# A change to a kernel

A Trainium2 kernel in Tile. Each change is traced through the code before it is run; then its result is given, and at the end why.

## The inputs

From the reference program:

~~~python
D_MODEL = 1024
BATCH = 1
SEQ = 512
DEPTH = 1
PLE_DIM = 256
D_MIX = D_MODEL
D_SSM = D_MIX // 2
SSM_GROUP = 16
N_SSM_GROUPS = D_SSM // SSM_GROUP
SSM_STATE = 64
D_SGU = D_MIX - D_SSM
SGU_CHUNK = 128
N_SGU_HEADS = 4
SGU_HEAD_DIM = D_SGU // N_SGU_HEADS
D_IN = D_SSM + 2 * D_SGU
PEER_HEADS = 8
PEER_NKEYS = 128
PEER_NEXPERTS = PEER_NKEYS * PEER_NKEYS
PEER_TOPK = 16
PEER_HALF = 128
PEER_QDIM = 2 * PEER_HALF
PEER_BLOCK = 128
EPS = 1e-6
kernel_name = "hymba_s5_sgu_peer_block"
_first_inputs = setup_inputs
_narrow_inputs = setup_inputs
~~~

The reference program's inputs, by name, type and shape:

~~~text
x: float32 [1, 512, 1024]
p: float32 [1, 1, 512, 256]
ln_mix_g: float32 [1, 1024]
w_in: float32 [1, 1024, 1536]
s5_a_re: float32 [1, 32, 64]
s5_a_im: float32 [1, 32, 64]
s5_log_dt: float32 [1, 32]
s5_b_re: float32 [1, 32, 64, 16]
s5_b_im: float32 [1, 32, 64, 16]
s5_c_re: float32 [1, 32, 16, 64]
s5_c_im: float32 [1, 32, 16, 64]
s5_d: float32 [1, 512]
glu_w: float32 [1, 512, 512]
glu_b: float32 [1, 512]
sgu_ln_g: float32 [1, 512]
sgu_ln_b: float32 [1, 512]
sgu_ws: float32 [1, 4, 128, 128]
sgu_b: float32 [1, 4, 128]
out_norm_ssm: float32 [1, 512]
out_norm_sgu: float32 [1, 512]
w_out: float32 [1, 1024, 1024]
ln_ffn_g: float32 [1, 1024]
peer_wq: float32 [1, 1024, 2048]
peer_keys: float32 [1, 8, 2, 128, 128]
peer_u: float32 [1, 16384, 1024]
peer_v: float32 [1, 16384, 1024]
ple_norm_g: float32 [1, 1024]
ple_w_gate: float32 [1, 1024, 1024]
ple_w_proj: float32 [1, 256, 1024]
final_g: float32 [1024]
~~~

## The kernel

This version passes the check below. Parts that the changes do not touch are left out, as marked.

~~~python
import math
from contextlib import ExitStack
import concourse.bass as bass
import concourse.tile as tile
from concourse import mybir
from concourse.masks import make_identity
from concourse._compat import with_exitstack
F32 = mybir.dt.float32
F32R = mybir.dt.float32r
BF16 = mybir.dt.bfloat16
I32 = mybir.dt.int32
U32 = mybir.dt.uint32
AF = mybir.ActivationFunctionType
ALU = mybir.AluOpType
AX = mybir.AxisListType
PSUM = bass.MemoryType.PSUM
P = 128
D = 1024
T = 512
NT = T // P
ND = D // P
DS = 512
NF = DS // P
NPAIR = 16
L = 4
NJ = T // L
H = 8
K = 16
NK = 128
EPS = 1e-6
NEG = -3.0e38
MAGIC = 12582912.0
CHAIN0 = 44
NS = 128
TD = T - NS
TC = 32
NDC = TD // TC
RG = 4
NAHEAD = 34
AHEAD = 32
HB = 4
NSC = 12
WB = 3
W8 = 4
BACK = "VVVV"
SCE = "GVVV"
XSE = "VVAV"
RENG = "VVVV"
UEV = "AAAA"
LNE = "VVVG"
WENG = "VGGGVGGGGGGG"
OA = 3
OB = 3
OHE = ("PAVV", "PAVV", "PAVV", "PAVV", "PAVV", "PPVV")
GBEG = 3
GEND = 8
WGE = "VVVVV"
SEND = 6
NEXT = 0
VPRE = 16
PARTS = 4
PRE0 = 10
PRE = 24
PREX = 1
PREY = 1
COLS = {}
# ... lines 67 to 71 left out
NCOL = _o
ROWS = {"ln_g": (0, 512), "ln_b": (512, 512), "ffn": (1024, 1024), "fin": (2048, 1024)}
NROW = 3072
NCAND = 16 + 7 * 8 + 8
class Interleaved:
    def __init__(self, eng):
        self.eng, self.queue = eng, []
    def __getattr__(self, name):
        f = getattr(self.eng, name)
        def issue(*a, **k):
            r = f(*a, **k)
            self.pump(1)
            return r
        return issue
    def pump(self, n=None):
        while self.queue and n != 0:
            self.queue.pop(0)()
            n = None if n is None else n - 1
class Deferred:
    def __init__(self, eng):
        self.eng, self.ops = eng, []
    def __getattr__(self, name):
        f = getattr(self.eng, name)
        return lambda *a, **k: self.ops.append(lambda: f(*a, **k))
    def take(self):
        ops, self.ops = self.ops, []
        return ops
def merged(*lists):
    out = []
    lists = [list(x) for x in lists]
    while any(lists):
        for x in lists:
            if x:
                out.append(x.pop(0))
    return out
@with_exitstack
def tile_hybrid_block(ctx: ExitStack, tc: tile.TileContext, x, p_t, cols_d, rows_d, w_in, s5_b, s5_c, glu_w, ws_t,
                      w_out, wq, keys_t, uv, ut, ple_wg, ple_wp, out, dbg=None):
    nc = tc.nc
    V, S, G, PE = Interleaved(nc.vector), nc.scalar, nc.gpsimd, nc.tensor
    def dump(name, ap):
        if dbg is not None and name in dbg:
            nc.sync.dma_start(dbg[name], ap)
    base = ctx.enter_context(tc.tile_pool(name="base", bufs=1))
    ident = base.tile([P, P], F32, name="ident")
    make_identity(nc, ident)
    cols = base.tile([P, NCOL], F32, name="cols")
    nc.sync.dma_start(cols, cols_d)
    mhalf = base.tile([P, 16], F32, name="mhalf")
    G.memset(mhalf, -0.5)
    ones = base.tile([P, 2], F32, name="ones")
    G.memset(ones, 1.0)
    def col(name, j=0, n=1):
        o, _ = COLS[name]
        return cols[:, o + j:o + j + n]
    def row_tile(pool, name, t=None):
        o, n = ROWS[name]
        if t is None:
            t = pool.tile([P, n], F32, name="row_" + name)
        nc.sync.dma_start(t, bass.AP(tensor=rows_d.tensor, offset=rows_d.offset + o, ap=[[0, P], [1, n]]))
        return t
    small = ctx.enter_context(tc.tile_pool(name="small", bufs=4))
    psums = ExitStack()
    psa, psb = (psums.enter_context(tc.tile_pool(name=n, bufs=4, space=PSUM)) for n in ("psa", "psb"))
    ps = psb
    def pst(name, pool=None):
        return (pool or ps).tile([P, 512], F32, name=name, tag="ps")
    def rstd_of(ss, n, inv):
        r = small.tile([P, n], F32, name="rstd", tag=f"rstd{n}")
        G.tensor_scalar(r, ss, inv, EPS, op0=ALU.mult, op1=ALU.add)
        G.tensor_tensor(r, r, mhalf[:, :n], op=ALU.pow)
        return r
    def mm3(o, lhs, rhs, start, stop):
        (lh, ll), (rh, rl) = lhs, rhs
        PE.matmul(o, lh, rh, start=start, stop=False)
        PE.matmul(o, lh, rl, start=False, stop=False)
        PE.matmul(o, ll, rh, start=False, stop=stop)
    def split_sb(hi, lo, src, eng=None):
        S.copy(hi, src)
        (eng or V).tensor_tensor(lo, src, hi.bitcast(F32), op=ALU.subtract)
    def split_scaled(hi, lo, src, scale):
        S.activation(hi, src, AF.Copy, scale=scale)
        V.scalar_tensor_tensor(lo, src, scale, hi.bitcast(F32), op0=ALU.mult, op1=ALU.subtract)
    def w_load(src, nk, n):
        w = stage.tile([P, nk, n], F32, name="wstage", tag="wstage")
        nc.sync.dma_start(w, src.rearrange("(a p) n -> p a n", p=P))
        return w
    def w_split(w, pool, name, eng, tag=None, bufs=1):
        nk, n = w.shape[1], w.shape[2]
        hi = pool.tile([P, nk, n], F32R, name=name + "h", tag=(tag or name) + "h", bufs=bufs)
        lo = pool.tile([P, nk, n], F32R, name=name + "l", tag=(tag or name) + "l", bufs=bufs)
        split_sb(hi, lo, w, eng)
        return [(hi[:, a, :], lo[:, a, :]) for a in range(nk)]
    def cmul(e, o_re, o_im, ar, ai, br, bi, t1):
        e.tensor_tensor(t1, ai, bi, op=ALU.mult)
        e.tensor_tensor(o_re, ar, br, op=ALU.mult)
        e.tensor_tensor(o_re, o_re, t1, op=ALU.subtract)
        e.tensor_tensor(t1, ai, br, op=ALU.mult)
        e.tensor_tensor(o_im, ar, bi, op=ALU.mult)
        e.tensor_tensor(o_im, o_im, t1, op=ALU.add)
    dpool = ctx.enter_context(tc.tile_pool(name="dram", bufs=1, space=bass.MemoryType.DRAM))
    hsb = base.tile([P, NT, D], F32, name="hsb")
    front = ExitStack()
    fp = front.enter_context(tc.tile_pool(name="front", bufs=1))
    stage = front.enter_context(tc.tile_pool(name="stage", bufs=3))
    s5 = ExitStack()
    sp = s5.enter_context(tc.tile_pool(name="s5", bufs=1, side="right"))
    fw = s5.enter_context(tc.tile_pool(name="fw", bufs=2, side="right"))
    win = ExitStack()
    wp = win.enter_context(tc.tile_pool(name="win", bufs=1))
    wt = win.enter_context(tc.tile_pool(name="wint", bufs=WB))
    ysT = [fp.tile([P, T], F32, name=f"ysT{f}") for f in range(NF)]
    gu_ = fp.tile([P, NT, 512], F32, name="gu")
    gu = [gu_[:, i, :] for i in range(NT)]
    gv = [fp.tile([P, 512], F32, name=f"gv{i}") for i in range(NT)]
    u4 = sp.tile([P, NPAIR, NJ], F32, name="u4")
    for i in range(NT):
        nc.sync.dma_start(hsb[:, i, :], x[i * P:(i + 1) * P, :])
    b_pad = sp.tile([P, 2, NPAIR, 32], F32, name="b_pad")
    c_pad = sp.tile([P, 2, NPAIR, 32], F32, name="c_pad")
    nc.sync.dma_start(b_pad, s5_b)
    nc.sync.dma_start(c_pad, s5_c)
    def w_part(off, c):
        st = w_load(w_in[2 * c * P:(2 * c + 2) * P, off:off + 512], 2, 512)
        return w_split(st, wt, "win", V if WENG[4 * (off // 512) + c] == "V" else G, bufs=WB)
    xss = small.tile([P, NT], F32, name="xss")
# ... lines 198 to 205 left out
    def transpose_split(pool, tiles, gain, name, dest=None):
        n = tiles[0].shape[-1] // P
        res = []
        for c in range(n):
            pt = pst("ptr")
            for i in range(NT):
                PE.transpose(pt[:, i * P:(i + 1) * P], tiles[i][:, c * P:(c + 1) * P], ident)
            if dest:
                hi, lo = dest[c]
            else:
                hi, lo = (pool.tile([P, T], F32R, name=f"{name}{z}{c}") for z in "hl")
            split_scaled(hi, lo, pt, col(gain, c))
            res.append((hi, lo))
        return res
# ... lines 220 to 230 left out
                e = S.copy if UEV[q] == "A" else V.tensor_copy
                e(u4[32 * t:32 * t + 32, f * 4 + q, :], pz[f][32 * q:32 * q + 32, t:T:L])
    pjd = dpool.tile([NT, P, D], F32, name="pjd")
# ... lines 234 to 248 left out
    W = V
    cnt = [0]
    def pt16(name=None):
        cnt[0] += 1
        return sp.tile(pq, F32, name=name or f"s5p{cnt[0]}")
    def g_ts(o, i, s1, s2, op0, op1=None):
        if op1 is None:
            W.tensor_scalar(o, i, s1, None, op0=op0)
        else:
            W.tensor_scalar(o, i, s1, s2, op0=op0, op1=op1)
    def g_tt(o, a, b, op):
        W.tensor_tensor(o, a, b, op=op)
    LN2H, LN2L = 0.693359375, -2.12194440e-4
    def round_(o, i):
        g_ts(o, i, MAGIC, None, ALU.add)
        g_ts(o, o, MAGIC, None, ALU.subtract)
    def exp16(src, name):
        xx, n, r, q = (sp.tile(pq, F32, name=f"e{z}", tag=f"e{z}") for z in "xnrq")
# ... lines 267 to 276 left out
        ni = sp.tile(pq, I32, name="eni", tag="eni")
# ... lines 278 to 306 left out
    qc, qs = pt16(), pt16()
# ... lines 308 to 310 left out
    W.scalar_tensor_tensor(qs, qm, 1.0, t2, op0=ALU.is_equal, op1=ALU.subtract)
    e1c, e1s = pt16(), pt16()
    cmul(W, e1c, e1s, qc, qs, cr, sr, t1)
    pwr = sp.tile([P, NPAIR, L], F32, name="pwr")
    pwi = sp.tile([P, NPAIR, L], F32, name="pwi")
# ... lines 316 to 323 left out
    t3, t4_ = pt16(), pt16()
    def csquare(src):
        o = (pt16(), pt16())
        cmul(W, o[0], o[1], *src, *src, t3)
        g_tt(t3, o[0], o[0], ALU.mult)
        g_tt(t4_, o[1], o[1], ALU.mult)
        g_tt(t3, t3, t4_, ALU.add)
        g_ts(t3, t3, -0.5, 1.5, ALU.mult, ALU.add)
        g_tt(o[0], o[0], t3, ALU.mult)
        g_tt(o[1], o[1], t3, ALU.mult)
        return o
# ... lines 335 to 351 left out
    nci = sp.tile([P, NPAIR, 32], F32, name="nci")
    G.tensor_scalar(nci, c_pad[:, 1], -1.0, None, op0=ALU.mult)
    prr, pri = (sp.tile([P, NPAIR, L - 1], F32, name=f"pr{z}") for z in "ri")
# ... lines 355 to 357 left out
    RR, QQ, WW, TT, PV, GG, HH = {}, {}, {}, {}, {}, {}, {}
    def s5_r(g, e):
        g4 = slice(4 * g, 4 * g + 4)
        rr, ri = (fw.tile([P, 4, L, 32], F32, name=f"rr{z}", bufs=2) for z in "ri")
        t3 = fw.tile([P, 4, L - 1, 32], F32, name="t3")
        one = lambda a: a[:, g4, None].to_broadcast([P, 4, 32])
        cmul(e, rr[:, :, 3, :], ri[:, :, 3, :], one(co_re), one(co_im), b_pad[:, 0, g4, :], b_pad[:, 1, g4, :],
             t3[:, :, 0, :])
        shp = [P, 4, L - 1, 32]
        cmul(e, rr[:, :, 0:3, :], ri[:, :, 0:3, :], prr[:, g4, :, None].to_broadcast(shp),
             pri[:, g4, :, None].to_broadcast(shp), rr[:, :, 3:4, :].to_broadcast(shp),
             ri[:, :, 3:4, :].to_broadcast(shp), t3)
        RR[g] = rr, ri
    def s5_q(g):
        g4 = slice(4 * g, 4 * g + 4)
        qr, nqi = (fw.tile([P, 4, L, 32], F32, name=f"q{z}") for z in "ri")
        tq = fw.tile([P, 4, L, 32], F32, name="tq", bufs=1)
        a_r, a_i = (a[:, g4, :, None].to_broadcast([P, 4, L, 32]) for a in (pwr, pwi))
        c_r, c_i = (a[:, g4, None, :].to_broadcast([P, 4, L, 32]) for a in (c_pad[:, 0], nci))
        G.tensor_tensor(tq, a_i, c_i, op=ALU.mult)
        G.tensor_tensor(qr, a_r, c_r, op=ALU.mult)
        G.tensor_tensor(qr, qr, tq, op=ALU.add)
        G.tensor_tensor(tq, a_i, c_r, op=ALU.mult)
        G.tensor_tensor(nqi, a_r, c_i, op=ALU.mult)
        G.tensor_tensor(nqi, nqi, tq, op=ALU.subtract)
        QQ[g] = qr, nqi
    def s5_par(g):
        rr, ri = RR.pop(g)
        flat = lambda a: a.rearrange("p t c -> p (t c)")
        t4 = fw.tile([P, 4, L, 32], F32, name="t4")
# ... lines 388 to 393 left out
        w4 = [fw.tile([P, 4, P], F32, name=f"w4{z}") for z in "ri"]
        for z, src in enumerate((rr, ri)):
# ... lines 396 to 408 left out
    def s5_pv(g):
        w4 = WW.pop(g)
        pv = [pst("pv") for _ in range(2)]
        for z in range(2):
            for q in range(4):
                PE.matmul(pv[z][:, q * P:(q + 1) * P], w4[z][:, q, :], u4[:, 4 * g + q, :], start=True, stop=True)
        PV[g] = [a.rearrange("p (q j) -> p q j", q=4) for a in pv]
    def s5_scan(g):
# ... lines 417 to 419 left out
        dre, dim_, tm = (fw.tile([P, 4, NJ], F32, name=f"sc{z}", bufs=1) for z in range(3))
        gre, gim = (fw.tile([P, 4, NJ], F32, name=f"sg{z}", bufs=2) for z in range(2))
# ... lines 422 to 436 left out
    def s5_back(g, e):
        gre, gim = GG.pop(g)
        hre, him = (fw.tile([P, 4, NJ], F32, name=f"hs{z}", bufs=1) for z in range(2))
        tm2 = fw.tile([P, 4, NJ], F32, name="tm2", bufs=1)
        cmul(V if e == "V" else G, hre, him, rc[:, 4 * g:4 * g + 4, :], rs[:, 4 * g:4 * g + 4, :], gre, gim, tm2)
        HH[g] = hre, him
    def s5_out(g):
        (qr, nqi), t4, (hre, him) = QQ.pop(g), TT.pop(g), HH.pop(g)
        flat = lambda a: a.rearrange("p t c -> p (t c)")
        py = pst("py")
        for q in range(4):
            o = py[:, q * P:(q + 1) * P]
            PE.matmul(o, flat(t4[:, q]), u4[:, 4 * g + q, :], start=True, stop=False)
            PE.matmul(o, flat(qr[:, q]), hre[:, q, :], start=False, stop=False)
            PE.matmul(o, flat(nqi[:, q]), him[:, q, :], start=False, stop=True)
        for q in range(4):
            for t in range(L):
                S.activation(ysT[g][32 * q:32 * q + 32, t:T:L], py[32 * t:32 * t + 32, q * P:(q + 1) * P], AF.Gelu)
    rc = sp.tile([P, NPAIR, NJ], F32, name="rc")
    rs = sp.tile([P, NPAIR, NJ], F32, name="rs")
# ... lines 457 to 462 left out
    while n < NJ:
        en = es.pop(0)
        tt = fw.tile([P, NPAIR, NJ // 2], F32, name="tt", bufs=1)
# ... lines 466 to 494 left out
    rp_ = late.enter_context(tc.tile_pool(name="late", bufs=1, side="right"))
# ... lines 496 to 498 left out
    for f in range(NF):
        hi = rp_.tile([P, T], F32R, name=f"ysh{f}")
        lo = rp_.tile([P, T], F32R, name=f"ysl{f}")
# ... lines 502 to 504 left out
    for fo in range(NF):
        pg = pst("pg")
# ... lines 507 to 509 left out
        sg = rp_.tile([P, T], F32, name="sg", bufs=2)
        S.activation(sg, pg, AF.Sigmoid, bias=col("glu_b", fo))
        V.tensor_tensor(ysT[fo], ysT[fo], sg, op=ALU.mult)
        hi = rp_.tile([P, T], F32R, name=f"mixh{fo}")
        lo = rp_.tile([P, T], F32R, name=f"mixl{fo}")
        split_scaled(hi, lo, ysT[fo], col("on_ssm", fo))
        mixs.append((hi, lo))
        S.activation(ysT[fo], ysT[fo], AF.Square)
    wo = [w_split(w_load(w_out[c * P:(c + 1) * P, :], 1, D), rp_, f"wos{c}", G if c % 2 else V)[0] for c in range(NF)]
    prs = pst("prs")
    for i in range(NT):
        for f in range(NF):
            PE.matmul(prs[:, 2 * i:2 * i + 2], ysT[f][:, i * P:(i + 1) * P], ones, start=f == 0, stop=f == NF - 1)
    rss = small.tile([P, 2 * NT], F32, name="rss")
    V.tensor_copy(rss, prs[:, 0:2 * NT])
    rss = rstd_of(rss, 2 * NT, 1.0 / DS)
    def out_mm(mix, wo, i, o):
        po = pst("po", psa)
        for c in range(NF):
            mh, ml = mix[c]
            wh, wl = wo[c]
            mm3(po, (mh[:, i * P:(i + 1) * P], ml[:, i * P:(i + 1) * P]),
                (wh[:, o * 512:(o + 1) * 512], wl[:, o * 512:(o + 1) * 512]), c == 0, c == NF - 1)
        return po
    for i in range(NT):
        for o in range(2):
            hs = hsb[:, i, o * 512:(o + 1) * 512]
            V.scalar_tensor_tensor(hs, out_mm(mixs, wo, i, o), rss[:, 2 * i:2 * i + 1], hs, op0=ALU.mult, op1=ALU.add)
    mid = ExitStack()
    mp = mid.enter_context(tc.tile_pool(name="mid", bufs=1))
    mw = mid.enter_context(tc.tile_pool(name="midw", bufs=1))
    def wo_part(c):
        return w_split(w_load(w_out[c * P:(c + 1) * P, :], 1, D), mp, "w8", G if c % 2 else V, bufs=W8)[0]
    ln_g, ln_b = row_tile(mp, "ln_g"), row_tile(mp, "ln_b")
    wsm = mp.tile([P, NF, P], F32, name="wsm")
    nc.sync.dma_start(wsm, ws_t)
    for h in range(NF):
        G.affine_select(wsm[:, h, :], wsm[:, h, :], pattern=[[1, P]], compare_op=ALU.is_ge, fill=0.0, base=0,
                        channel_multiplier=-1)
    def norm_v(i):
        st = small.tile([P, NF, 6], F32, name="bnst")
        mv = small.tile([P, NF, 2], F32, name="bnmv")
# ... lines 552 to 554 left out
        r = small.tile([P, NF], F32, name="lnr")
        G.tensor_scalar(r, mv[:, :, 1], 1.0, EPS, op0=ALU.mult, op1=ALU.add)
        G.tensor_tensor(r, r, mhalf[:, :NF], op=ALU.pow)
        for h in range(NF):
            sl = slice(h * P, (h + 1) * P)
            V.tensor_scalar(gv[i][:, sl], gv[i][:, sl], mv[:, h, 0:1], r[:, h:h + 1], op0=ALU.subtract, op1=ALU.mult)
        (V if LNE[i] == "V" else G).tensor_tensor(gv[i], gv[i], ln_g, op=ALU.mult)
        G.tensor_tensor(gv[i], gv[i], ln_b, op=ALU.add)
    def mix_v(i):
        pm = pst("pm")
        for h in range(NF):
            PE.matmul(pm[:, h * P:(h + 1) * P], wsm[:, h, :], gv[i][:, h * P:(h + 1) * P], start=True, stop=True)
        for h in range(NF):
            sl = slice(h * P, (h + 1) * P)
            V.scalar_tensor_tensor(gu[i][:, sl], pm[:, sl], col("bs", h), gu[i][:, sl], op0=ALU.add, op1=ALU.mult)
        ss = small.tile([P, 1], F32, name="ssg")
        S.activation(gv[i], gu[i], AF.Square, accum_out=ss)
        V.tensor_scalar(gu[i], gu[i], rstd_of(ss, 1, 1.0 / DS), None, op0=ALU.mult)
# ... lines 573 to 577 left out
    hss = small.tile([P, NT], F32, name="hss")
    hr_ = []
    for i in range(NT):
# ... lines 581 to 583 left out
        S.activation(gu_.rearrange("p (z a) n -> p z (a n)", z=2)[:, i % 2], hsb[:, i, :], AF.Square,
                     accum_out=hss[:, i:i + 1])
        hr_.append(rstd_of(hss[:, i:i + 1], 1, 1.0 / D))
    late.close()
    mid.close()
    front.close()
    psums.close()
    ps = ctx.enter_context(tc.tile_pool(name="ps", bufs=6, space=PSUM))
    ps2 = ctx.enter_context(tc.tile_pool(name="ps2", bufs=2, space=PSUM))
    dump("h", hsb)
    ctx.enter_context(tc.manual_schedule())
    peer = ExitStack()
    pp = peer.enter_context(tc.tile_pool(name="peer", bufs=1))
    idx = pp.tile([P, H * K], I32, name="idx")
    gates = [pp.tile([P, H * K], F32, name="gate0")]
    hrow0 = pp.tile([P, D], F32, name="hrow0")
    ub = peer.enter_context(tc.tile_pool(name="ub", bufs=2))
    gab = peer.enter_context(tc.tile_pool(name="gab", bufs=NAHEAD))
    gd = dpool.tile([NDC, P, NK * TC], F32, name="gd")
    ret = ExitStack()
    rp = ret.enter_context(tc.tile_pool(name="ret", bufs=1))
    iota = rp.tile([P, NK], F32, name="iota")
    G.iota(iota, pattern=[[1, NK]], base=0, channel_multiplier=0, allow_small_or_imprecise_dtypes=True)
    qs = ExitStack()
    qp = qs.enter_context(tc.tile_pool(name="qp", bufs=1))
    gates += [qp.tile([P, H * K], F32, name=f"gate{i}") for i in range(1, NT)]
    i12 = [qp.tile([P, 2, H * K], F32, name=f"i12_{i}") for i in range(NT)]
    tops = [qp.tile([P, H, K], F32, name=f"tops{i}") for i in range(NT)]
    number = qp.tile([P, K, K], BF16, name="number")
    V.tensor_copy(number, iota[:, 0:K, None].to_broadcast([P, K, K]))
    qw = qs.enter_context(tc.tile_pool(name="qw", bufs=2))
    rw = qs.enter_context(tc.tile_pool(name="retw", bufs=2))
    ga, BS, QT = {}, {}, {}
    NB = 2 * H + NK
    def b_load(n):
        if n < NB:
            BS[n] = ub.tile([P, ND, P], F32, name="ust", bufs=3)
            nc.sync.dma_start(BS[n], wq[n] if n < 2 * H else ut[n - 2 * H])
    def b_split(n):
        if n < NB:
            hi = ub.tile([P, ND, P], F32R, name="uh")
            lo = ub.tile([P, ND, P], F32R, name="ul")
            split_sb(hi, lo, BS[n], G)
            BS[n] = hi, lo
    def b_mm(n):
        if n >= NB:
            return
        hi, lo = BS.pop(n)
        p_ = pst("pq", ps2)
        t0 = 0 if n < 2 * H else NS
        for c in range(ND):
            mm3(p_[:, 0:T - t0], (hi[:, c, :], lo[:, c, :]), (hn[c][0][:, t0:T], hn[c][1][:, t0:T]), c == 0, c == ND - 1)
        if n < 2 * H:
            QT[n] = qw.tile([P, T], F32, name="qt")
            S.copy(QT[n], p_)
        else:
            ga[n - 2 * H] = gab.tile([P, TD], F32, name="ga")
            S.activation(ga[n - 2 * H], p_[:, 0:TD], AF.Gelu)
    def b_step(n):
        b_load(n + 3)
        b_split(n + 1)
        b_mm(n)
    keys = qw.tile([P, 2 * H, NK], F32, name="keys", bufs=1)
    hp = ExitStack()
    hpool = hp.enter_context(tc.tile_pool(name="hrows", bufs=1))
    hrow = [hrow0] + [hpool.tile([P, D], F32, name=f"hrow{i}") for i in range(1, NT)]
    for n in range(3):
        b_load(n)
    g_ffn = row_tile(hpool, "ffn")
    nc.sync.dma_start(keys, keys_t)
    for i in range(NT):
        V.tensor_scalar(hrow[i], hsb[:, i, :], hr_[i], None, op0=ALU.mult)
    hn4 = [[pp.tile([P, 4, T], F32R, name=f"hn{z}{c}") for z in "hl"] for c in range(2)]
# ... lines 657 to 659 left out
    V.tensor_tensor(hrow0, hrow0, g_ffn, op=ALU.mult)
    hp.close()
    def top16(lists):
        lists = [(v, d, x, rw.tile([P, P], F32, name="scr", bufs=4)[:, 0:x.shape[-1]]) for v, d, x in lists]
        for v, d, x, y in lists:
            V.max(v[:, 0:8], x)
        for v, d, x, y in lists:
            V.match_replace(y, v[:, 0:8], x, NEG)
        for v, d, x, y in lists:
            V.max(v[:, 8:16], y)
        for v, d, x, y in lists:
            V.max_index(d[:, 0:8], v[:, 0:8], x)
        for v, d, x, y in lists:
            V.max_index(d[:, 8:16], v[:, 8:16], y)
    def choose(i, h0, s16, i16, between=None):
        fid = rw.tile([P, 2, HB, K], BF16, name="fid")
        V.tensor_copy(fid, i16.rearrange("p h z k -> p z h k"))
        cand = rw.tile([P, HB, NCAND], F32, name="cand")
        s1, s2 = s16[:, :, 0, :], s16[:, :, 1, :]
        V.tensor_tensor(cand[:, :, 0:16], s2, s1[:, :, 0:1].to_broadcast([P, HB, 16]), op=ALU.add)
        V.tensor_tensor(cand[:, :, 16:72].rearrange("p h (a b) -> p h a b", b=8),
                        s2[:, :, None, 0:8].to_broadcast([P, HB, 7, 8]),
                        s1[:, :, 1:8, None].to_broadcast([P, HB, 7, 8]), op=ALU.add)
        V.tensor_tensor(cand[:, :, 72:80], s1[:, :, 8:16], s2[:, :, 0:1].to_broadcast([P, HB, 8]), op=ALU.add)
        ci = rw.tile([P, HB, K], U32, name="ci")
        top16([(tops[i][:, h0 + h, :], ci[:, h, :], cand[:, h, :]) for h in range(HB)])
        if between:
            between()
        pos, ia, t8 = (rw.tile([P, HB, K], F32, name=n) for n in ("pos", "ia", "t8"))
        iab = rw.tile([P, 2, HB, K], BF16, name="iab")
        V.tensor_copy(pos, ci)
        V.tensor_scalar(ia, pos, -11.5, 0.125, op0=ALU.add, op1=ALU.mult)
        V.tensor_scalar(ia, ia, MAGIC, None, op0=ALU.add)
        V.tensor_scalar(ia, ia, MAGIC, 0.0, op0=ALU.subtract, op1=ALU.max)
        V.scalar_tensor_tensor(ia, pos, -64.0, ia, op0=ALU.add, op1=ALU.max)
        V.tensor_scalar(t8, ia, 8.0, 8.0, op0=ALU.mult, op1=ALU.add)
        V.scalar_tensor_tensor(t8, ia, 16.0, t8, op0=ALU.mult, op1=ALU.min)
        V.scalar_tensor_tensor(t8, ia, 64.0, t8, op0=ALU.add, op1=ALU.min)
        V.tensor_copy(iab[:, 0], ia)
        V.tensor_tensor(iab[:, 1], pos, t8, op=ALU.subtract)
        shp = [P, 2 * HB, K, K]
        flat = lambda a: a.rearrange("p z h k -> p (z h) k")
        oh = rw.tile(shp, BF16, name="oh", bufs=1)
        V.tensor_tensor(oh, number[:, None].to_broadcast(shp), flat(iab)[:, :, None, :].to_broadcast(shp), op=ALU.is_equal)
        V.tensor_tensor(oh, oh, flat(fid)[:, :, :, None].to_broadcast(shp), op=ALU.mult)
        n = K // 2
        while n > 1:
            V.tensor_tensor(oh[:, :, 0:n], oh[:, :, 0:n], oh[:, :, n:2 * n], op=ALU.add)
            n //= 2
        V.tensor_tensor(i12[i][:, :, h0 * K:(h0 + HB) * K].rearrange("p z (h k) -> p z h k", h=HB),
                        oh[:, :, 0].rearrange("p (z h) k -> p z h k", z=2), oh[:, :, 1].rearrange("p (z h) k -> p z h k", z=2),
                        op=ALU.add)
    def softmax_a(i):
        g3 = gates[i].rearrange("p (h k) -> p h k", h=H)
        V.tensor_tensor(g3, tops[i], tops[i][:, :, 0:1].to_broadcast([P, H, K]), op=ALU.subtract)
    def softmax_b(i):
        g3 = gates[i].rearrange("p (h k) -> p h k", h=H)
        zs = small.tile([P, H], F32, name="zs")
        V.tensor_reduce(zs, g3, axis=AX.X, op=ALU.add)
        V.reciprocal(zs, zs)
        V.tensor_tensor(g3, g3, zs[:, :, None].to_broadcast([P, H, K]), op=ALU.mult)
    order = list(range(NS // P, NT)) + list(range(NS // P))
    psc = {}
    b_step(0)
    for blk in range(2 * H):
        b_step(blk + 1)
        h, b = divmod(blk, 2)
        hb = h // HB * HB
        if blk % (2 * HB) == 0:
            s16 = [rw.tile([P, HB, 2, K], F32, name=f"s16_{i}") for i in range(NT)]
            i16 = [rw.tile([P, HB, 2, K], U32, name=f"i16_{i}") for i in range(NT)]
        if b == 0:
            psc = [pst("psc") for _ in range(NT)]
        qt = QT.pop(blk)
        for i in range(NT):
            PE.matmul(psc[i][:, b * P:(b + 1) * P], qt[:, i * P:(i + 1) * P], keys[:, blk, :], start=True, stop=True)
        if b == 1:
            scs = {}
            for i in order:
                scs[i] = qw.tile([P, 2, P], F32, name="sc", bufs=NSC)
                S.copy(scs[i].rearrange("p a b -> p (a b)"), psc[i][:, 0:2 * P])
            for i in order:
                top16([(s16[i][:, h - hb, a, :], i16[i][:, h - hb, a, :], scs[i][:, a, :]) for a in range(2)])
            if hb == 0 and h == HB - 1:
                first = [(i, hb, s16[i], i16[i]) for i in order]
            elif hb:
                choose(*first.pop(0))
    done = 1
    def ahead(upto):
        nonlocal done
        while done < upto:
            b_step(2 * H + done)
            done += 1
    ahead(PRE0)
    for n, i in enumerate(order):
        choose(i, hb, s16[i], i16[i], lambda: softmax_a(i))
        ahead(PRE0 + (n + 1) * (PRE - PRE0) // NT)
    for i in order:
        S.activation(gates[i], gates[i], AF.Exp)
    ahead(PRE + PREX)
    for i in order:
        softmax_b(i)
    V.scalar_tensor_tensor(idx, i12[0][:, 0], float(NK), i12[0][:, 1], op0=ALU.mult, op1=ALU.add)
    def slots(i):
        trp = pst("trp")
        for z, src in enumerate((i12[i][:, 0], i12[i][:, 1], gates[i])):
            PE.transpose(trp[:, z * P:(z + 1) * P], src, ident)
        tr = rp.tile([P, 3, P], F32, name=f"tr{i}")
        S.copy(tr.rearrange("p a b -> p (a b)"), trp[:, 0:3 * P])
        return tr
    trs = {i: slots(i) for i in range(NS // P, NT)}
    qs.close()
    lp = ExitStack()
    vg = lp.enter_context(tc.tile_pool(name="vg", bufs=2, side="right"))
    VS, AS, GS, GR = {}, {}, {}, {}
    def v_load(r):
        st = vg.tile([P, D], F32, name="vst")
        nc.sync.dma_start(st, uv[r * P:(r + 1) * P, D:])
        VS[r] = st
    def g_load(r, n=NDC):
        if r % RG == 0:
            gr = vg.tile([P, NDC, RG, TC], F32, name="gread")
            nc.sync.dma_start(gr[:, 0:n].rearrange("p c r t -> p c (r t)"),
                              gd[0:n, :, r * TC:(r + RG) * TC].rearrange("c p n -> p c n"))
            GR[r // RG] = gr
    gs = ExitStack()
    gw = gs.enter_context(tc.tile_pool(name="gw", bufs=2))
    steps = [(i, c, t0) for i in range(NS // P, NT) for c in range(P // TC) for t0 in range(0, TC, 4)]
    OH = {}
    def one_hots(n):
        i, c, t0 = steps[n]
        t = c * TC + t0
        o2 = gw.tile([P, 4, NK], F32, name="o2", bufs=OB)
        V.tensor_tensor(o2, iota[:, None, :].to_broadcast([P, 4, NK]),
                        trs[i][:, 1, t:t + 4, None].to_broadcast([P, 4, NK]), op=ALU.is_equal)
        o1 = []
        for a, e in enumerate(OHE[n % len(OHE)]):
            i1, g = trs[i][:, 0, t + a:t + a + 1], trs[i][:, 2, t + a:t + a + 1]
            o1.append(gw.tile([P, NK], F32, name="o1" + e, bufs={"A": OB, "P": OB + 2, "V": 2 * OB}[e]))
            if e == "A":
                S.activation(o1[a], iota, AF.Abs, bias=i1, scale=-1.0)
                S.activation(o1[a], o1[a], AF.Relu, bias=g, scale=-2.0)
            else:
                (V if e == "V" else G).tensor_scalar(o1[a], iota, i1, g, op0=ALU.is_equal, op1=ALU.mult)
        OH[n] = o1, o2
    for n in range(OA):
        one_hots(n)
    ahead(PRE + PREX + PREY)
    for n, (i, c, t0) in enumerate(steps):
        if n + OA < len(steps):
            one_hots(n + OA)
        if n == len(steps) - VPRE:
            v_load(0)
            v_load(1)
        if t0 == 0:
            stg = gw.tile([P, NK, TC], F32, name="stg")
        pg = pst("pgm")
        o1, o2 = OH.pop(n)
        for a in range(4):
            PE.matmul(pg[:, a * P:(a + 1) * P], o2[:, a], o1[a], start=True, stop=True)
        S.copy(stg[:, :, t0:t0 + 4].rearrange("p r t -> p t r"), pg.rearrange("p (t r) -> p t r", t=4))
        if n == len(steps) - 1:
            V.tensor_copy(GR[0][:, NDC - 1], stg[:, 0:RG, :])
        if t0 + 4 == TC:
            parts = PARTS if n == len(steps) - 1 else 1
            for z in range(parts):
                sl = slice(z * NK // parts, (z + 1) * NK // parts)
                nc.sync.dma_start(gd[(i * P - NS) // TC + c, :, sl.start * TC:sl.stop * TC],
                                  stg[:, sl].rearrange("p r t -> p (r t)"))
            if n == len(steps) - 1 - TC // 4:
                g_load(0, NDC - 1)
        ahead(PRE + PREX + PREY + (n + 1) * (AHEAD - PRE - PREX - PREY) // len(steps))
    gs.close()
    ret.close()
    vb = lp.enter_context(tc.tile_pool(name="vb", bufs=2, reuse_waits="tile"))
    gp = lp.enter_context(tc.tile_pool(name="gath", bufs=3, reuse_waits="tile"))
    sg_ = lp.enter_context(tc.tile_pool(name="sparse", bufs=1, reuse_waits="tile"))
    y0 = sg_.tile([P, D], F32, name="y0", tag="y0")
    dots, act = (sg_.tile([P, H * K], F32, name=n) for n in ("dots", "act"))
    yp = [[pst("yp") for o in range(2)] for i in range(TD // P)]
    def gather(r):
        gt = gp.tile([P, 2 * D], F32, name="g")
        G.indirect_dma_start(out=gt, out_offset=None, in_=uv,
                             in_offset=bass.IndirectOffsetOnAxis(ap=idx[:, r:r + 1], axis=0))
        GS[r] = gt
    def v_split(r):
        st = VS[r]
        vh = vb.tile([P, D], F32R, name="vh")
        vl = vb.tile([P, D], F32R, name="vl")
        split_sb(vh, vl, st, V)
        VS[r] = vh, vl
    def a_split(r):
        a_ = ga.pop(r)
        a3 = a_.rearrange("p (c t) -> p c t", c=NDC)
        V.tensor_tensor(a3, a3, GR[r // RG][:, :, r % RG, :], op=ALU.mult)
        ah = vb.tile([P, TD], F32R, name="ah")
        al = vb.tile([P, TD], F32R, name="al")
        split_sb(ah, al, a_, V)
        AS[r] = ah, al
    def y_mm(r):
        ah, al = AS.pop(r)
        vh, vl = VS.pop(r)
        for i in range(TD // P):
            for o in range(2):
                sl, so = slice(i * P, (i + 1) * P), slice(o * 512, (o + 1) * 512)
                mm3(yp[i][o], (ah[:, sl], al[:, sl]), (vh[:, so], vl[:, so]), r == 0, r == NK - 1)
    def dot_step(k):
        V.scalar_tensor_tensor(GS[k][:, 0:D], GS[k][:, 0:D], 1.0, hrow0, op0=ALU.mult, op1=ALU.mult, accum_out=dots[:, k:k + 1])
    def act_step(k, n):
        S.activation(act[:, k:k + n], dots[:, k:k + n], AF.Gelu)
        V.tensor_tensor(act[:, k:k + n], act[:, k:k + n], gates[0][:, k:k + n], op=ALU.mult)
    def y_step(k):
        t = GS.pop(k)
        if k == 0:
            V.tensor_scalar(y0, t[:, D:], act[:, 0:1], None, op0=ALU.mult)
        else:
            V.scalar_tensor_tensor(y0, t[:, D:], act[:, k:k + 1], y0, op0=ALU.mult, op1=ALU.add)
    WG, PJ, hr_t = {}, {}, {}
    def wg_load(c):
        BS[NB + c] = ub.tile([P, ND, P], F32, name="ust", bufs=3).rearrange("p a b -> p (a b)")
        nc.sync.dma_start(BS[NB + c], ple_wg[c * P:(c + 1) * P, :])
    def wg_split(c, eng):
        eng = {"V": V, "G": G}[eng]
        if c < 2:
            hi, lo = (ub.tile([P, ND, P], F32R, name=z).rearrange("p a b -> p (a b)") for z in ("uh", "ul"))
        elif c == 5:
            hi = vg.tile([P, NDC * RG * TC], F32R, name="gread")[:, 0:D]
            lo = sg_.tile([P, D], F32R, name="wg5l", tag="y0")
        elif c < 5:
            g2 = gp.tile([P, 2 * D], F32R, name="g")
            hi, lo = g2[:, 0:D], g2[:, D:]
        else:
            hi, lo = (vb.tile([P, D], F32R, name=z) for z in ("vh", "vl"))
        w = BS.pop(NB + c)
        if eng is G:
            S.activation(w, w, AF.Copy, scale=col("ple", c))
            split_sb(hi, lo, w, G)
        else:
            split_scaled(hi, lo, w, col("ple", c))
        WG[c] = hi, lo
    def t_rows(i, c, pool=None):
        pt = pst("ptr", pool)
        for a in range(4):
            PE.transpose(pt[:, a * P:(a + 1) * P], hsb[:, i, (4 * c + a) * P:(4 * c + a + 1) * P], ident)
        hi, lo = (a[:, :, i * P:(i + 1) * P] for a in hn4[c])
        split_sb(hi, lo, pt.rearrange("p (a t) -> p a t", a=4))
    def t_norm(i):
        ss = small.tile([P, 1], F32, name="sst")
        junk = vg.tile([P, D], F32, name="vst")
        S.activation(junk, hsb[:, i, :], AF.Square, accum_out=ss)
        hr_t[i] = rstd_of(ss, 1, 1.0 / D)
    def t_gate(i, o, pool=None):
        sl = slice(o * 512, (o + 1) * 512)
        pg = pst("pg", pool)
        for c in range(ND):
            hh, hl = hn[c]
            wh, wl = WG[c]
            mm3(pg, (hh[:, i * P:(i + 1) * P], hl[:, i * P:(i + 1) * P]), (wh[:, sl], wl[:, sl]), c == 0, c == ND - 1)
        return pg
    def pj_load(i):
        PJ[i] = ub.tile([P, ND, P], F32, name="ust", bufs=3).rearrange("p a b -> p (a b)")
        nc.sync.dma_start(PJ[i], pjd[i])
    def t_out(i, pgs):
        pj = PJ.pop(i)
        ss = small.tile([P, 2], F32, name="ssf")
        for o in range(2):
            hs, pjo = (a[:, o * 512:(o + 1) * 512] for a in (hsb[:, i, :], pj))
            sg = vg.tile([P, D], F32, name="vst")[:, 0:512]
            S.activation(sg, pgs[o], AF.Sigmoid, scale=hr_t[i])
            V.tensor_tensor(sg, sg, pjo, op=ALU.mult)
            V.tensor_tensor(hs, hs, sg, op=ALU.add)
# ... lines 931 to 933 left out
        r = small.tile([P, 1], F32, name="rstd", tag="rstd1")
# ... lines 935 to 1014 left out
_INS = ["x", "p_t", "cols", "rows", "w_in", "s5_b", "s5_c", "glu_w", "ws_t", "w_out", "wq", "keys_t", "uv", "ut", "ple_wg",
# ... lines 1016 to 1019 left out
    def colw(a):
        return a.reshape(-1, P).T
    def state(a):
        return a.reshape(NPAIR, 2, 64).transpose(1, 2, 0).reshape(P, NPAIR)
# ... lines 1024 to 1031 left out
    def pad(re, im):
        a = np.zeros((2, 64, 2, NPAIR, 2, 16), re.dtype)
        for k, m in enumerate((re, im)):
            m = m.reshape(NPAIR, 2, 64, 16)
            for g in range(2):
                a[g, :, k, :, g, :] = m[:, g].transpose(1, 0, 2)
        return a.reshape(P, 2, NPAIR, 32)
# ... lines 1039 to 1050 left out
def kernel(**inputs):
# ... lines 1052 to 1059 left out
    for name in _INS:
        a = lay[name]
        arrays[f"in_{name}"] = a
        args.append(nc.dram_tensor(f"in_{name}", a.shape, _mybir.dt.from_np(a.dtype), kind="ExternalInput").ap())
    args.append(nc.dram_tensor("out_0", (T, D), F32, kind="ExternalOutput").ap())
# ... lines 1065 to 1069 left out
~~~

## The check

Each version is built for the chip and then run in the instruction-level simulator with its race detector on. The run must end, and the outputs must be finite and agree with the reference within bounds. A version can fail by a data race, a semaphore race, a deadlock, NaN or inf, wrong values, a read of memory that it has not written, or a refusal by the build. The simulator fills memory that was never written with NaN and refuses most reads of bytes that still belong to an earlier tile. Tile gives a tile its slot at its first write; tiles of one tag take their slots in the order in which the code first writes them, while other ready work may be reordered; a deadlock over slots is found when the kernel is built. The race detector takes semaphore waits and drains, with what follows from them, as order. Queue order serves between TensorE's matmuls and transposes, except in the row-tile case below; on another engine it does not order a compute instruction's write after an earlier compute instruction's read, whatever the distance. It also counts as data races, when nothing orders them, two engines on one PSUM bank and 32-partition quadrant, reads included; two matmuls from different row tiles of one tiling mode into one bank and quadrant; and two Pool instructions in which different Q7 cores both read or both write the same 16 partitions, the cores being counted from each operand's start partition. A wait on an engine's compute instruction covers its earlier compute instructions. Most reads of SBUF or PSUM bytes last written under another tensor's name are refused, padding included.

## Change 1, to the kernel above

~~~diff
--- before.py
+++ after.py
@@ -1,3 +1,4 @@
+import itertools
 import math
 from contextlib import ExitStack
 import concourse.bass as bass
@@ -36,8 +37,8 @@
 TC = 32
 NDC = TD // TC
 RG = 4
-NAHEAD = 34
-AHEAD = 32
+NAHEAD = 32
+AHEAD = 30
 HB = 4
 NSC = 12
 WB = 3
@@ -49,20 +50,25 @@
 UEV = "AAAA"
 LNE = "VVVG"
 WENG = "VGGGVGGGGGGG"
-OA = 3
+OA = 2
 OB = 3
-OHE = ("PAVV", "PAVV", "PAVV", "PAVV", "PAVV", "PPVV")
+OHE2 = ("PAVV", "PAVV", "PAVV", "PAVV", "PAVV", "PPVV")
 GBEG = 3
+OHE = ("PAPA",)
 GEND = 8
 WGE = "VVVVV"
 SEND = 6
 NEXT = 0
 VPRE = 16
-PARTS = 4
-PRE0 = 10
-PRE = 24
+PRE0 = 7
 PREX = 1
-PREY = 1
+PRE = 22
+NQ1 = 26
+PUMP = 6
+OBA = 6
+OBP = 6
+OBV = 4
+REST = (2,), (3, 0)
 COLS = {}
 _o = 0
 for _n, _w in (("ln_mix", 8), ("ln_ffn", 8), ("ple", 8), ("glu_b", 4), ("on_ssm", 4), ("on_sgu", 4),
@@ -605,14 +611,15 @@
     iota = rp.tile([P, NK], F32, name="iota")
     G.iota(iota, pattern=[[1, NK]], base=0, channel_multiplier=0, allow_small_or_imprecise_dtypes=True)
     qs = ExitStack()
-    qp = qs.enter_context(tc.tile_pool(name="qp", bufs=1))
+    qp = qs.enter_context(tc.tile_pool(name="qp", bufs=1, side="right"))
     gates += [qp.tile([P, H * K], F32, name=f"gate{i}") for i in range(1, NT)]
     i12 = [qp.tile([P, 2, H * K], F32, name=f"i12_{i}") for i in range(NT)]
     tops = [qp.tile([P, H, K], F32, name=f"tops{i}") for i in range(NT)]
     number = qp.tile([P, K, K], BF16, name="number")
     V.tensor_copy(number, iota[:, 0:K, None].to_broadcast([P, K, K]))
-    qw = qs.enter_context(tc.tile_pool(name="qw", bufs=2))
-    rw = qs.enter_context(tc.tile_pool(name="retw", bufs=2))
+    rw = qs.enter_context(tc.tile_pool(name="retw", bufs=2, side="right"))
+    qws = ExitStack()
+    qw = qws.enter_context(tc.tile_pool(name="qw", bufs=2))
     ga, BS, QT = {}, {}, {}
     NB = 2 * H + NK
     def b_load(n):
@@ -659,65 +666,112 @@
     transpose_split(None, hrow, "ln_ffn", None, dest=hn)
     V.tensor_tensor(hrow0, hrow0, g_ffn, op=ALU.mult)
     hp.close()
+    def run(gen, n=None):
+        while n != 0 and next(gen, gen) is not gen:
+            n = None if n is None else n - 1
     def top16(lists):
         lists = [(v, d, x, rw.tile([P, P], F32, name="scr", bufs=4)[:, 0:x.shape[-1]]) for v, d, x in lists]
         for v, d, x, y in lists:
             V.max(v[:, 0:8], x)
+            yield
         for v, d, x, y in lists:
             V.match_replace(y, v[:, 0:8], x, NEG)
+            yield
         for v, d, x, y in lists:
             V.max(v[:, 8:16], y)
+            yield
         for v, d, x, y in lists:
             V.max_index(d[:, 0:8], v[:, 0:8], x)
+            yield
         for v, d, x, y in lists:
             V.max_index(d[:, 8:16], v[:, 8:16], y)
-    def choose(i, h0, s16, i16, between=None):
-        fid = rw.tile([P, 2, HB, K], BF16, name="fid")
+            yield
+    def choose(i, h0, s16, i16):
+        fid = rw.tile([P, 2, HB, K], BF16, name="fid", bufs=1)
         V.tensor_copy(fid, i16.rearrange("p h z k -> p z h k"))
-        cand = rw.tile([P, HB, NCAND], F32, name="cand")
+        yield
+        cand = rw.tile([P, HB, NCAND], F32, name="cand", bufs=1)
         s1, s2 = s16[:, :, 0, :], s16[:, :, 1, :]
         V.tensor_tensor(cand[:, :, 0:16], s2, s1[:, :, 0:1].to_broadcast([P, HB, 16]), op=ALU.add)
+        yield
         V.tensor_tensor(cand[:, :, 16:72].rearrange("p h (a b) -> p h a b", b=8),
                         s2[:, :, None, 0:8].to_broadcast([P, HB, 7, 8]),
                         s1[:, :, 1:8, None].to_broadcast([P, HB, 7, 8]), op=ALU.add)
+        yield
         V.tensor_tensor(cand[:, :, 72:80], s1[:, :, 8:16], s2[:, :, 0:1].to_broadcast([P, HB, 8]), op=ALU.add)
-        ci = rw.tile([P, HB, K], U32, name="ci")
-        top16([(tops[i][:, h0 + h, :], ci[:, h, :], cand[:, h, :]) for h in range(HB)])
-        if between:
-            between()
-        pos, ia, t8 = (rw.tile([P, HB, K], F32, name=n) for n in ("pos", "ia", "t8"))
-        iab = rw.tile([P, 2, HB, K], BF16, name="iab")
+        yield
+        ci = rw.tile([P, HB, K], U32, name="ci", bufs=1)
+        yield from top16([(tops[i][:, h0 + h, :], ci[:, h, :], cand[:, h, :]) for h in range(HB)])
+        pos, ia, t8 = (rw.tile([P, HB, K], F32, name=n, bufs=1) for n in ("pos", "ia", "t8"))
+        iab = rw.tile([P, 2, HB, K], BF16, name="iab", bufs=1)
         V.tensor_copy(pos, ci)
+        yield
         V.tensor_scalar(ia, pos, -11.5, 0.125, op0=ALU.add, op1=ALU.mult)
+        yield
         V.tensor_scalar(ia, ia, MAGIC, None, op0=ALU.add)
+        yield
         V.tensor_scalar(ia, ia, MAGIC, 0.0, op0=ALU.subtract, op1=ALU.max)
+        yield
         V.scalar_tensor_tensor(ia, pos, -64.0, ia, op0=ALU.add, op1=ALU.max)
+        yield
         V.tensor_scalar(t8, ia, 8.0, 8.0, op0=ALU.mult, op1=ALU.add)
+        yield
         V.scalar_tensor_tensor(t8, ia, 16.0, t8, op0=ALU.mult, op1=ALU.min)
+        yield
         V.scalar_tensor_tensor(t8, ia, 64.0, t8, op0=ALU.add, op1=ALU.min)
+        yield
         V.tensor_copy(iab[:, 0], ia)
+        yield
         V.tensor_tensor(iab[:, 1], pos, t8, op=ALU.subtract)
+        yield
         shp = [P, 2 * HB, K, K]
         flat = lambda a: a.rearrange("p z h k -> p (z h) k")
         oh = rw.tile(shp, BF16, name="oh", bufs=1)
         V.tensor_tensor(oh, number[:, None].to_broadcast(shp), flat(iab)[:, :, None, :].to_broadcast(shp), op=ALU.is_equal)
+        yield
         V.tensor_tensor(oh, oh, flat(fid)[:, :, :, None].to_broadcast(shp), op=ALU.mult)
+        yield
         n = K // 2
         while n > 1:
             V.tensor_tensor(oh[:, :, 0:n], oh[:, :, 0:n], oh[:, :, n:2 * n], op=ALU.add)
+            yield
             n //= 2
         V.tensor_tensor(i12[i][:, :, h0 * K:(h0 + HB) * K].rearrange("p z (h k) -> p z h k", h=HB),
                         oh[:, :, 0].rearrange("p (z h) k -> p z h k", z=2), oh[:, :, 1].rearrange("p (z h) k -> p z h k", z=2),
                         op=ALU.add)
-    def softmax_a(i):
-        g3 = gates[i].rearrange("p (h k) -> p h k", h=H)
-        V.tensor_tensor(g3, tops[i], tops[i][:, :, 0:1].to_broadcast([P, H, K]), op=ALU.subtract)
-    def softmax_b(i):
-        g3 = gates[i].rearrange("p (h k) -> p h k", h=H)
-        zs = small.tile([P, H], F32, name="zs")
-        V.tensor_reduce(zs, g3, axis=AX.X, op=ALU.add)
-        V.reciprocal(zs, zs)
-        V.tensor_tensor(g3, g3, zs[:, :, None].to_broadcast([P, H, K]), op=ALU.mult)
+        yield
+    def softmax(tiles):
+        for i in tiles:
+            S.activation(gates[i], gates[i], AF.Exp)
+        for i in tiles:
+            g3 = gates[i].rearrange("p (h k) -> p h k", h=H)
+            zs = small.tile([P, H], F32, name="zs")
+            V.tensor_reduce(zs, g3, axis=AX.X, op=ALU.add)
+            yield
+            V.reciprocal(zs, zs)
+            yield
+            V.tensor_tensor(g3, g3, zs[:, :, None].to_broadcast([P, H, K]), op=ALU.mult)
+            yield
+    trs = {}
+    def slots(i):
+        trp = pst("trp")
+        for z, src in enumerate((i12[i][:, 0], i12[i][:, 1], gates[i])):
+            PE.transpose(trp[:, z * P:(z + 1) * P], src, ident)
+        trs[i] = rp.tile([P, 3, P], F32, name=f"tr{i}")
+        S.copy(trs[i].rearrange("p a b -> p (a b)"), trp[:, 0:3 * P])
+    def pick(tiles):
+        for i in tiles:
+            yield from choose(i, hb, s16[i], i16[i])
+            g3 = gates[i].rearrange("p (h k) -> p h k", h=H)
+            V.tensor_tensor(g3, tops[i], tops[i][:, :, 0:1].to_broadcast([P, H, K]), op=ALU.subtract)
+            yield
+        yield from softmax(tiles)
+        for i in tiles:
+            if i * P >= NS:
+                slots(i)
+            else:
+                V.scalar_tensor_tensor(idx, i12[0][:, 0], float(NK), i12[0][:, 1], op0=ALU.mult, op1=ALU.add)
+                yield
     order = list(range(NS // P, NT)) + list(range(NS // P))
     psc = {}
     b_step(0)
@@ -739,35 +793,68 @@
                 scs[i] = qw.tile([P, 2, P], F32, name="sc", bufs=NSC)
                 S.copy(scs[i].rearrange("p a b -> p (a b)"), psc[i][:, 0:2 * P])
             for i in order:
-                top16([(s16[i][:, h - hb, a, :], i16[i][:, h - hb, a, :], scs[i][:, a, :]) for a in range(2)])
+                run(top16([(s16[i][:, h - hb, a, :], i16[i][:, h - hb, a, :], scs[i][:, a, :]) for a in range(2)]))
             if hb == 0 and h == HB - 1:
                 first = [(i, hb, s16[i], i16[i]) for i in order]
             elif hb:
-                choose(*first.pop(0))
+                run(choose(*first.pop(0)))
     done = 1
     def ahead(upto):
         nonlocal done
         while done < upto:
             b_step(2 * H + done)
             done += 1
+    qws.close()
+    first = pick(order[:1])
     ahead(PRE0)
-    for n, i in enumerate(order):
-        choose(i, hb, s16[i], i16[i], lambda: softmax_a(i))
-        ahead(PRE0 + (n + 1) * (PRE - PRE0) // NT)
-    for i in order:
-        S.activation(gates[i], gates[i], AF.Exp)
-    ahead(PRE + PREX)
-    for i in order:
-        softmax_b(i)
-    V.scalar_tensor_tensor(idx, i12[0][:, 0], float(NK), i12[0][:, 1], op0=ALU.mult, op1=ALU.add)
-    def slots(i):
-        trp = pst("trp")
-        for z, src in enumerate((i12[i][:, 0], i12[i][:, 1], gates[i])):
-            PE.transpose(trp[:, z * P:(z + 1) * P], src, ident)
-        tr = rp.tile([P, 3, P], F32, name=f"tr{i}")
-        S.copy(tr.rearrange("p a b -> p (a b)"), trp[:, 0:3 * P])
-        return tr
-    trs = {i: slots(i) for i in range(NS // P, NT)}
+    run(first)
+    rest = itertools.chain(*(pick(z) for z in REST))
+    gs = ExitStack()
+    gw = gs.enter_context(tc.tile_pool(name="gw", bufs=2))
+    steps = [(i, c, t0) for i in range(NS // P, NT) for c in range(P // TC) for t0 in range(0, TC, 4)]
+    OH = {}
+    def one_hots(n):
+        i, c, t0 = steps[n]
+        t = c * TC + t0
+        tr = trs[i]
+        o2 = gw.tile([P, 4, NK], F32, name="o2", bufs=OB)
+        V.tensor_tensor(o2, iota[:, None, :].to_broadcast([P, 4, NK]),
+                        tr[:, 1, t:t + 4, None].to_broadcast([P, 4, NK]), op=ALU.is_equal)
+        o1 = []
+        pat = OHE if n < NQ1 else OHE2
+        for a, e in enumerate(pat[n % len(pat)]):
+            i1, g = tr[:, 0, t + a:t + a + 1], tr[:, 2, t + a:t + a + 1]
+            o1.append(gw.tile([P, NK], F32, name="o1" + e, bufs={"A": OBA, "P": OBP, "V": OBV}[e]))
+            if e == "A":
+                S.activation(o1[a], iota, AF.Abs, bias=i1, scale=-1.0)
+                S.activation(o1[a], o1[a], AF.Relu, bias=g, scale=-2.0)
+            else:
+                (V if e == "V" else G).tensor_scalar(o1[a], iota, i1, g, op0=ALU.is_equal, op1=ALU.mult)
+        OH[n] = o1, o2
+    def quad(n):
+        nonlocal stg
+        i, c, t0 = steps[n]
+        if t0 == 0:
+            stg = gw.tile([P, NK, TC], F32, name="stg")
+        pg = pst("pgm")
+        o1, o2 = OH.pop(n)
+        for a in range(4):
+            PE.matmul(pg[:, a * P:(a + 1) * P], o2[:, a], o1[a], start=True, stop=True)
+        S.copy(stg[:, :, t0:t0 + 4].rearrange("p r t -> p t r"), pg.rearrange("p (t r) -> p t r", t=4))
+        if n == len(steps) - 1:
+            V.tensor_copy(GR[0][:, NDC - 1], stg[:, 0:RG, :])
+        if t0 + 4 == TC:
+            nc.sync.dma_start(gd[(i * P - NS) // TC + c], stg.rearrange("p r t -> p (r t)"))
+    stg = None
+    for n in range(OA):
+        one_hots(n)
+    ahead(PRE0 + PREX)
+    for n in range(NQ1):
+        one_hots(n + OA)
+        quad(n)
+        run(rest, PUMP)
+        ahead(PRE0 + PREX + (n + 1) * (PRE - PRE0 - PREX) // NQ1)
+    run(rest)
     qs.close()
     lp = ExitStack()
     vg = lp.enter_context(tc.tile_pool(name="vg", bufs=2, side="right"))
@@ -782,53 +869,16 @@
             nc.sync.dma_start(gr[:, 0:n].rearrange("p c r t -> p c (r t)"),
                               gd[0:n, :, r * TC:(r + RG) * TC].rearrange("c p n -> p c n"))
             GR[r // RG] = gr
-    gs = ExitStack()
-    gw = gs.enter_context(tc.tile_pool(name="gw", bufs=2))
-    steps = [(i, c, t0) for i in range(NS // P, NT) for c in range(P // TC) for t0 in range(0, TC, 4)]
-    OH = {}
-    def one_hots(n):
-        i, c, t0 = steps[n]
-        t = c * TC + t0
-        o2 = gw.tile([P, 4, NK], F32, name="o2", bufs=OB)
-        V.tensor_tensor(o2, iota[:, None, :].to_broadcast([P, 4, NK]),
-                        trs[i][:, 1, t:t + 4, None].to_broadcast([P, 4, NK]), op=ALU.is_equal)
-        o1 = []
-        for a, e in enumerate(OHE[n % len(OHE)]):
-            i1, g = trs[i][:, 0, t + a:t + a + 1], trs[i][:, 2, t + a:t + a + 1]
-            o1.append(gw.tile([P, NK], F32, name="o1" + e, bufs={"A": OB, "P": OB + 2, "V": 2 * OB}[e]))
-            if e == "A":
-                S.activation(o1[a], iota, AF.Abs, bias=i1, scale=-1.0)
-                S.activation(o1[a], o1[a], AF.Relu, bias=g, scale=-2.0)
-            else:
-                (V if e == "V" else G).tensor_scalar(o1[a], iota, i1, g, op0=ALU.is_equal, op1=ALU.mult)
-        OH[n] = o1, o2
-    for n in range(OA):
-        one_hots(n)
-    ahead(PRE + PREX + PREY)
-    for n, (i, c, t0) in enumerate(steps):
+    for n in range(NQ1, len(steps)):
         if n + OA < len(steps):
             one_hots(n + OA)
         if n == len(steps) - VPRE:
             v_load(0)
             v_load(1)
-        if t0 == 0:
-            stg = gw.tile([P, NK, TC], F32, name="stg")
-        pg = pst("pgm")
-        o1, o2 = OH.pop(n)
-        for a in range(4):
-            PE.matmul(pg[:, a * P:(a + 1) * P], o2[:, a], o1[a], start=True, stop=True)
-        S.copy(stg[:, :, t0:t0 + 4].rearrange("p r t -> p t r"), pg.rearrange("p (t r) -> p t r", t=4))
-        if n == len(steps) - 1:
-            V.tensor_copy(GR[0][:, NDC - 1], stg[:, 0:RG, :])
-        if t0 + 4 == TC:
-            parts = PARTS if n == len(steps) - 1 else 1
-            for z in range(parts):
-                sl = slice(z * NK // parts, (z + 1) * NK // parts)
-                nc.sync.dma_start(gd[(i * P - NS) // TC + c, :, sl.start * TC:sl.stop * TC],
-                                  stg[:, sl].rearrange("p r t -> p (r t)"))
-            if n == len(steps) - 1 - TC // 4:
-                g_load(0, NDC - 1)
-        ahead(PRE + PREX + PREY + (n + 1) * (AHEAD - PRE - PREX - PREY) // len(steps))
+        quad(n)
+        if n == len(steps) - 1 - TC // 4:
+            g_load(0, NDC - 1)
+        ahead(PRE + (n + 1 - NQ1) * (AHEAD - PRE) // (len(steps) - NQ1))
     gs.close()
     ret.close()
     vb = lp.enter_context(tc.tile_pool(name="vb", bufs=2, reuse_waits="tile"))
~~~

### Trace

1. Hunks in order.
- `import itertools`.
- `NAHEAD` 34→32 (slots of tag `ga`), `AHEAD` 32→30.
- `OA` 2, `OHE = ("PAPA",)`, `OHE2` the old patterns; `PRE0` 7, `PRE` 22, `NQ1` 26, `PUMP` 6; o1 bufs 6/6/4; `REST = (2,), (3, 0)`; `PARTS`, `PREY` removed.
- `qp`, `rw` go to the right side; `qw` gets its own stack `qws`.
- `run` added; `top16`, `choose` become generators; `fid, cand, ci, pos, ia, t8, iab` get bufs=1; `softmax`, `slots`, `pick` write `gates`, `zs`, `trp` (tag `ps`), `trs`, `idx`.
- Block loop uses `run`; `qws.close()`; `gw` opens before `qs.close()`; `one_hots`, `quad`; first loop of 26 steps pumps `rest`.
- Second loop over steps 26..95; `gd` store in one DMA; `g_load(0, NDC - 1)` moved out of the `t0 + 4 == TC` branch.

2. Is every generator driven? `top16` is called under `run(...)` or `yield from`; `choose` under `run` or `yield from`. `run(gen, n)` calls `next` while `n != 0`: with n=6 it issues six segments and loses none. `first = pick(order[:1])` rebinds `first` after its four entries were popped at h=4..7. `pick` reads `hb`, `s16`, `i16` late, at their final values hb=4, blk 8's tiles, as the old loop did.

3. Does `one_hots` find `trs[i]`? `order` = [1,2,3,0]; `steps` has 3×4×8 = 96 entries, 32 per tile. `run(first)` ends with `slots(1)`. The first loop calls `one_hots(n + 2)` for n=0..25, so up to step 27, all i=1. Step 32 (i=2) is requested at n=30, after `run(rest)` has run `slots(2)` and `slots(3)`. Yields: `choose` 4+20+10+2+3+1 = 40; `pick((2,))` 40+1+3 = 44; `pick((3,0))` 82+6+1 = 89; total 133, below 26×6 = 156. `rest` is exhausted at n=22, and `run(rest)` at the end is empty. No missing key.

4. Softmax order. Per tile: `g3 = tops - tops[:, :, 0:1]`, then `AF.Exp`, reduce, reciprocal, multiply. `tops[i]` heads 0..3 come from the `run(choose(*first.pop(0)))` calls, heads 4..7 from `choose` in `pick`, both before the subtraction. `idx` is written after `choose(0, ...)`, long before `gather`. `gates[0]` is normalised in `softmax((3,0))`. Abs and Relu activations between the Exp ones: the Trainium skill, ScalarE: Activation LUTs, states that the compiler places a table load before each activation needing one. Values are unchanged.

5. bufs=1 in `choose`. Only one `choose` is live: `itertools.chain` runs picks in sequence, and `top16` of the block loop finished earlier. `fid` of call k+1 is first written by `V.tensor_copy(fid, ...)`, after the last read of call k (`oh * fid`) was issued. Likewise `cand`, `ci`, `pos`, `ia`, `t8`, `iab`. Each slot wait points backwards on VectorE. `scr` bufs=4: four lists, all four read by `max_index` before the next `top16` writes.

6. o1/o2 slots. Trip n: `one_hots(n+2)` precedes `quad(n)`, so steps n, n+1, n+2 are live. `o2`: 3 live, bufs=3; step n+2 takes the slot of step n−1, read by `quad(n-1)`, already issued. "PAPA": 2 P and 2 A per step, 6 live each, bufs 6 and 6: exact fit, same backward wait. Switch at step 26: `pat[26 % 6]` = "PAVV". At most 2 V per step gives 6 live V tiles against `OBV = 4`. The old code had `2 * OB` = 6 with OA=3: 4 steps × 2 = 8 requested against 6, and `o2` 4 against 3, and passed. The disagreement needs resolving by running the waits.

7. Running the V waits. Steps 26, 27 hold four `o1V` slots (written at trips 24, 25). Trip 26: `one_hots(28)` writes `o2`, then two `o1V` tiles on VectorE, needing the slots of step 26, released by the matmuls of `quad(26)`, which come later in the code but on TensorE. Those matmuls need `o1`, `o2` of step 26 (already issued) and a `ps` slot for `pg`, freed by an `S.copy` of an earlier quad. On ScalarE `one_hots(28)` adds `o1A`, with 6 slots and at most 2+1+1+1 recent users: its wait is on older quads only. TensorE before `quad(26)` holds `b_mm` work depending on ScalarE/GpSimd splits and `ga` slots, none on this VectorE write. `S.copy` of `quad(25)` precedes. VectorE stalls until `quad(26)` ends; no cycle. At the last steps `V.tensor_copy(GR[0]...)` follows all one_hots.

8. `ps` tag, 6 slots. `trp` and `pgm` each are written by PE, read by the `S.copy` directly after. `slots(2)` transposes wait on VectorE work already issued. At trips below 24 no `o1V` exists; the picks end at trip 22, so no VectorE stall of step 7 stands before them. `psc` tiles were read by the `sc` copies.

9. `ga` slots. `ahead(AHEAD)` ends at n=95: 22+70×8//70 = 30, so `ga[0..29]`, 30 of 32 slots; margin 2 as before (32 of 34). The loop consuming them lies in lines 935–1014, left out, as does its use of `AHEAD`. The targets: first loop 8+(n+1)×14//26 reaches 22; monotone.

10. `gd` and `GR`. `stg` survives the loop break by `nonlocal`: step 24 opens chunk 3, steps 26..31 finish it. Chunk index (i×128−128)//32+c runs 0..11. `g_load(0, 11)` at n = 95−8 = 87, after `quad(87)` stored chunk 10 (i=3, c=2, t0=28). It reads `gd[0:11]`, all written; chunk 11 comes by the `tensor_copy` at n=95. `gd` is a pool tile, tracked. `v_load` at n=80 comes after `vg` opens.

11. Pool order. Left: pp, ub, gab, rp, qw (hpool closed), `qws.close()`, gw, then `gs.close()`, `ret.close()`. Right: qp, rw, `qs.close()`, vg. Both nest. After `qws.close()` nothing reads `keys`, `qt`, `sc`: `b_mm` uses `qw` only for n<16; `s16`, `i16` live in `rw`. After `qs.close()`, of what the picks produce, only `trs` (rp), `gates[0]`, `idx` (pp) are read. The `trs[2]` and `trs[3]` tiles are made in `rp` while `gw` is open; the old code made them while qp/qw/rw were open above `rp`.

12. Space, KiB per partition, new peak with gw beside qp and rw. base ≈ 17 (hsb 16, `NCOL` unseen); pp 0.5+0.5+4+hn4 32 = 37; ub 12+8+8 = 28; gab 32×1.5 = 48; rp 0.5+4.5 = 5; small ≈ 2. Sum 137. gw: o2 6, o1 16×0.5 = 8, stg 32 = 46. qp: 1.5+4+2+0.5 = 8. rw: scr 2, fid 0.25, cand 1.25, ci/pos/ia/t8 1, iab 0.25, oh 4, s16 and i16 8×2×0.5 = 8: 16.75. Total ≈ 208.

13. Within 5 KiB of the limit, so in bytes. The Trainium skill, SBUF — State Buffer, gives about 208 KiB usable, taken as about 212,800. pp 37888, ub 28672, gab 49152, rp 5120, gw 47104, qp 8192, rw 17152: 193280. base: ident 512, hsb 16384, mhalf 64, ones 32 padded, cols 4×NCOL unseen. Subtotal 210272, leaving about 2,500 for cols and small. small, 4 bufs: bnst 96×4 = 384, about 14 other tags at 32×4 = 1792, about 2180; about 350 bytes remain for `cols`, about 87 columns. Visible widths give 36 plus unseen ones. The total cannot be closed. Second phase: vg 8+12 = 20 KiB replaces 24.75, smaller.

14. Weighing. No ordering, slot or value fault was found; the riskiest access is the `o1V` write with four slots, closed by `quad(n)`'s matmuls depending only on earlier-issued work. The open risk is SBUF space, within a few hundred bytes on unseen lines, a build refusal if exceeded. The printed lines do not show an overflow; the forecast is a narrow pass.

Verdict before the run: it passes the check (chance of passing: 57 in 100).

### Result

The version passed the check.

## Why change 1 passed

A near version deadlocked:

~~~text
DeadlockException: Deadlock detected!
Tile o1A_4221 (needed by I-4222, InstActivation from kernel.py::829) is waiting for a slot of tag 'o1A' (without tag= or offset=, a tile's tag is its name) of pool 'gw' (bufs=3); all of that tag's slots are held by o1A_4158, o1A_4163, o1A_4216.
Tile o1P_4240 (needed by I-4241, InstTensorScalarPtr from kernel.py::832) is waiting for a slot of tag 'o1P' (without tag= or offset=, a tile's tag is its name) of pool 'gw' (bufs=4); all of that tag's slots are held by o1P_4156, o1P_4161, o1P_4214, o1P_4219.
If the tiles on a line above must be live at the same time, raise bufs= for their tag or give some of them another tag.
[cut]
~~~

From that version to this one:

~~~diff
--- before.py
+++ after.py
@@ -38,6 +38,6 @@
 NDC = TD // TC
 RG = 4
-NAHEAD = 34
-AHEAD = 32
+NAHEAD = 32
+AHEAD = 30
 HB = 4
 NSC = 12
@@ -51,5 +51,5 @@
 LNE = "VVVG"
 WENG = "VGGGVGGGGGGG"
-OA = 3
+OA = 2
 OB = 3
 OHE2 = ("PAVV", "PAVV", "PAVV", "PAVV", "PAVV", "PPVV")
@@ -66,7 +66,7 @@
 NQ1 = 26
 PUMP = 6
-OBA = 3
-OBP = 4
-OBV = 3
+OBA = 6
+OBP = 6
+OBV = 4
 REST = (2,), (3, 0)
 COLS = {}
~~~

The riskiest place is the slot count of the one-hot tiles. The rule comes from the code: trip n issues `one_hots(n + OA)` before `quad(n)`, and `OHE = ("PAPA",)` writes two `o1A` and two `o1P` per step. With `OA = 2`, three steps are live: 6 of each, matched by `OBA = 6` and `OBP = 6`. Each write reuses a slot read by `quad(n-1)`, already issued. `o1V` with `OBV = 4` waits only on `quad(n)`, which follows directly in the code.

The near version had `OA = 3`, `OBA = 3`, `OBP = 4`: 8 of each wanted. The message fits: `o1A_4221`, a step's second A tile, waits behind three holders, and `o1P_4240` behind four. The second A write of trip n then needs `quad(n+2)`.

The cut message does not print the cycle. It is likely trip 6, with queues in code order: ScalarE stalls in `one_hots(9)` for `quad(8)`. On TensorE `quad(8)` follows the `slots(2)` transposes of trip 7. These read `gates[2]`, whose `AF.Exp` (the 42nd `next` of `rest`) is queued behind the stalled write.

The original kernel wrote at most one A tile per step into 3 slots with `OA = 3`, so that wait reached only `quad(n)`. The build found the deadlock, so no program existed.

The trace in hindsight. Step 6 decided it, with 6 live against bufs 6 and 6; step 7 closed `o1V`. Step 14 ranked `o1V` and SBUF space as the main risks, while the near version deadlocked on `o1A` and `o1P`. Step 8 listed only VectorE work before the `slots(2)` transposes and omitted the ScalarE `AF.Exp`, the likely link in that cycle. The 6 `o1A` slots keep that link free here. Step 9 rested on left-out lines; step 13 guessed "about 14 other tags" and lacked `NCOL`. The pass settles both doubts for the build and simulator: the pools fit and the `ga` slots suffice. A chip run: not run.

To carry over. When a change alters lookahead depth or tiles per step of a tag, compare (lookahead + 1) × tiles per step with `bufs`. Where it falls short, find which later reader frees the slot, and check whether anything queued ahead of that reader depends on work behind the stalled write.
